# A change to a kernel

A Trainium2 kernel in Tile. Each change is traced through the code before it is run; then its result is given, and at the end why.

## The inputs

From the reference program:

~~~python
D_MODEL = 1024
BATCH = 1
SEQ = 256
DEPTH = 1
CHUNK = 64
Q_BLOCK = 128
HG_HEADS = 8
HG_DK = 128
HG_DV = D_MODEL // HG_HEADS
HG_KW = HG_HEADS * HG_DK
HG_VW = HG_HEADS * HG_DV
FOX_HEADS = 8
FOX_DH = 128
FOX_W = FOX_HEADS * FOX_DH
MEM_LEN = 256
MEM_HEADS = 4
MEM_DH = D_MODEL // MEM_HEADS
D_FF = 2816
N_BRANCH = 2
EPS = 1e-6
IN_SPLITS = [HG_KW, HG_KW, HG_VW, HG_VW, FOX_W, FOX_W, FOX_W, FOX_HEADS, N_BRANCH * D_MODEL]
IN_COLS = sum(IN_SPLITS)
IN_OFFSETS = list(np.cumsum(IN_SPLITS)[:-1])
kernel_name = "hgrn2_fox_macaron_sandwich_hybrid"
_drawn_inputs = setup_inputs
def setup_inputs(seed: int = 0) -> dict:
    key = jax.random.key(seed)
    ks = iter(jax.random.split(key, 40))
    f32 = jnp.float32
    def w(shape, fan_in):
        return jax.random.normal(next(ks), shape, f32) * (fan_in ** -0.5)
    def gain(shape):
        return 1.0 + 0.05 * jax.random.normal(next(ks), shape, f32)
    L, D = DEPTH, D_MODEL
    return {
        "x": jax.random.normal(next(ks), (BATCH, SEQ, D), f32),
        "mem": jax.random.normal(next(ks), (BATCH, MEM_LEN, D), f32),
        "ffn1_pre_g": gain((L, D)),
        "ffn1_w_in": w((L, D, 2 * D_FF), D),
        "ffn1_w_down": w((L, D_FF, D), D_FF),
        "ffn1_post_g": gain((L, D)),
        "mix_pre_g": gain((L, D)),
        "w_in": w((L, D, IN_COLS), D),
        "hg_lb_logits": 0.5 * jax.random.normal(next(ks), (L + 1, HG_HEADS, HG_DK), f32),
        "hg_norm_g": gain((L, HG_VW)),
        "fox_f_bias": 1.0 + 0.5 * jax.random.normal(next(ks), (L, FOX_HEADS), f32),
        "w_branch_a": w((L, HG_VW, D), HG_VW),
        "w_branch_b": w((L, FOX_W, D), FOX_W),
        "b_gate": 0.02 * jax.random.normal(next(ks), (L, N_BRANCH * D), f32),
        "w_out": w((L, D, D), D),
        "mix_post_g": gain((L, D)),
        "mem_pre_g": gain((L, D)),
        "mem_kv_g": gain((L, D)),
        "w_mq": w((L, D, D), D),
        "w_mkv": w((L, D, 2 * D), D),
        "w_mo": w((L, D, D), D),
        "mem_post_g": gain((L, D)),
        "ffn2_pre_g": gain((L, D)),
        "ffn2_w_in": w((L, D, 2 * D_FF), D),
        "ffn2_w_down": w((L, D_FF, D), D_FF),
        "ffn2_post_g": gain((L, D)),
    }
def setup_inputs(seed=0):
    import zlib
    import numpy as np
    out = dict(_drawn_inputs(seed))
    spreads = {}
    factors = {'b_gate': 8.0, 'ffn2_pre_g': 2.951, 'ffn2_post_g': 4.199}
    for name, (base, spread) in spreads.items():
        noise = np.random.default_rng([zlib.crc32(name.encode()), seed]).standard_normal(out[name].shape)
        drawn = base * np.exp(spread * noise) if base else spread * noise
        out[name] = __import__('jax').numpy.asarray(drawn.astype(out[name].dtype))
    for name, factor in factors.items():
        out[name] = (out[name] * factor).astype(out[name].dtype)
    return out
~~~

## The kernel

This version passes the check below. Parts that the changes do not touch are left out, as marked.

~~~python
import math
from contextlib import ExitStack, contextmanager
import concourse.bass as bass
import concourse.tile as tile
from concourse import mybir
from concourse.masks import make_identity
from concourse._compat import with_exitstack
F32 = mybir.dt.float32
F32R = mybir.dt.float32r
I32 = mybir.dt.int32
AF = mybir.ActivationFunctionType
ALU = mybir.AluOpType
AX = mybir.AxisListType
P = 128
D = 1024
T = 256
KB = D // P
D_FF = 2816
FC = 256
GF = 344
NFF = D_FF // FC
EPS = 1e-6
SC_RSTD = 0.375
BIG = 1e30
LEVELS = (0, 1, 2, 4, 8, 16, 32)
STAG = 3
L_ACT = 21
L_F1 = 24
L_IA = 36
L_WO = 28
L_MK = 108
L_MO = 21
L_F2 = 44
L_OA = 20
F_T = (8, 26)
F_O = (27, 42)
L_Y = 16
M_O = (24, 36)
R_AT = (18, 52, 86, 120, 160, 206, 252, 298, 344)
WARM = 8
X_AT = 11
QUADS = (4, 7)
_ORDER = [
    ("f1_in", 4 * NFF), ("f1_dn", 2 * NFF),
    ("q_a", 8), ("f_a", 8), ("i_a", 8), ("q_b", 8), ("k_b", 8), ("v_b", 8),
    ("gates", 16), ("br_a", 8), ("br_b", 8), ("w_out", 8),
    ("mk", 8), ("mv", 8), ("mq", 8), ("mo", 8),
    ("f2_in", 4 * NFF), ("f2_dn", 2 * NFF),
]
_AT = {}
_n = 0
for _name, _cnt in _ORDER:
    _AT[_name] = _n
    _n += _cnt
N_UNITS = _n
@with_exitstack
def block_kernel(ctx: ExitStack, tc: tile.TileContext, wts, head_in, gf_in, x_in, mem_in, memT_in, cols, rows, fbias, masks, out):
    nc = tc.nc
    V, S, G, PE = nc.vector, nc.scalar, nc.gpsimd, nc.tensor
    cp = ctx.enter_context(tc.tile_pool(name="consts", bufs=1))
    wp = ctx.enter_context(tc.tile_pool(name="weights", bufs=4))
    mp = ctx.enter_context(tc.tile_pool(name="data", bufs=21))
    sp = ctx.enter_context(tc.tile_pool(name="small", bufs=8))
    dp = ctx.enter_context(tc.tile_pool(name="dram", bufs=1, space=bass.MemoryType.DRAM))
    pp = ctx.enter_context(tc.tile_pool(name="psum", bufs=2, space=bass.MemoryType.PSUM))
    log = []
    def MM(*args, **kw):
        log.append(PE.matmul(*args, **kw).ins)
    @contextmanager
    def after(i):
        with tc.high_priority(), tc.issue_after(log[min(i, len(log) - 1)]):
            yield
    count = [0]
    def nm(s):
        count[0] += 1
        return f"{s}_{count[0]}"
    def m4(shape, dt=F32, n="m"):
        return mp.tile(shape, dt, tag="m4", name=nm(n))
    def s1(n=1, dt=F32, name="s"):
        return sp.tile([P, n], dt, tag=f"s{n}", name=nm(name), bufs=16)
    def acc():
        return pp.tile([P, 512], F32, tag="acc", name=nm("acc"), bufs=4)
    def mm():
        return pp.tile([P, 512], F32, tag="mm", name=nm("mm"), bufs=2)
    def trp():
        return pp.tile([P, 512], F32, tag="tr", name=nm("tr"), bufs=2)
    cache = {}
    loads = []
    def parts_of():
        return [wp.tile([P, D], F32R, tag=t, name=nm(t), bufs=8) for t in ("hi", "lo")]
    def load_split(src, n=512):
        raw = wp.tile([P, D], F32, tag="raw", name=nm("raw"), bufs=4)
        hi, lo = parts_of()
        r, h, l = raw, hi, lo
        if n < 512:
            r, h, l = (p.rearrange("p (k n) -> p k n", k=2)[:, :, :n] for p in (raw, hi, lo))
        loads.append(nc.sync.dma_start(r, src).ins)
        S.copy(h, r)
        V.tensor_tensor(out=l, in0=r, in1=h.bitcast(F32), op=ALU.subtract)
        return hi, lo
    def unit(name, i):
        u = _AT[name] + i
        if u not in cache:
            cache[u] = load_split(wts[u - 4])
        return cache[u]
    def chunk(name, c):
        return [unit(name, 4 * c + i) for i in range(4)]
    def blk(units, kb, n=512):
        hi, lo = units[kb // 2]
        o = (kb % 2) * 512
        return hi[:, o : o + n], lo[:, o : o + n]
    def split(hi, lo, src):
        S.copy(hi, src)
        V.tensor_tensor(out=lo, in0=src, in1=hi.bitcast(F32), op=ALU.subtract)
    class Pair:
        def __init__(self, n=2):
            self.h, self.l = [], []
            for _ in range(n):
                self.more()
        def more(self):
            self.h.append(m4([P, 4, T], F32R, "hT"))
            self.l.append(m4([P, 4, T], F32R, "lT"))
        def hi(self, kb, a=0, b=T):
            return self.h[kb // 4][:, kb % 4, a:b]
        def lo(self, kb, a=0, b=T):
            return self.l[kb // 4][:, kb % 4, a:b]
    def proj_tok(ps, X, units, h, n=512):
        a, b = h * P, h * P + P
        for kb in range(KB):
            wh, wl = blk(units, kb, n)
            MM(ps, X.hi(kb, a, b), wh, start=(kb == 0), stop=False)
            MM(ps, X.hi(kb, a, b), wl, start=False, stop=False)
            MM(ps, X.lo(kb, a, b), wh, start=False, stop=(kb == KB - 1))
    def proj_col(ps, X, units, cb):
        a, b = cb * P, cb * P + P
        for kb in range(KB):
            wh, wl = blk(units, kb)
            MM(ps, wh[:, a:b], X.hi(kb), start=(kb == 0), stop=False)
            MM(ps, wh[:, a:b], X.lo(kb), start=False, stop=False)
            MM(ps, wl[:, a:b], X.hi(kb), start=False, stop=(kb == KB - 1))
    def proj_col2(X, units, cbs):
        ps = mm()
        for j, cb in enumerate(cbs):
            proj_col(ps[:, j * T : (j + 1) * T], X, units, cb)
        return ps.rearrange("p (c t) -> p c t", c=2)
    def bc(a, shape, dim):
        return a.unsqueeze(dim).to_broadcast(shape)
    ones = cp.tile([P, P], F32, name="ones")
    V.memset(ones, 1.0)
    ident = cp.tile([P, P], F32, name="ident")
    make_identity(nc, ident)
    warm = s1(name="warm")
    xs = cp.tile([P, 2, D], F32, name="xs")
    cols_s = cp.tile([P, 64], F32, name="cols_s")
    fb_s = cp.tile([8, 1], F32, name="fb_s")
    masks_s = cp.tile([P, len(LEVELS), 64], I32, name="masks_s")
    junk = cp.tile([P, 512], F32, name="junk")
    G_F1, G_MIX, G_MEM, G_KV, G_F2, G_HG, C_LB = 0, 8, 16, 24, 32, 40, 48
    def rstd_of(s, scaled=True):
        v = s1(name="v")
        V.tensor_scalar(out=v, in0=s[:, 0:1], scalar1=s[:, 1:2], scalar2=D * EPS, op0=ALU.add, op1=ALU.add)
        y = s1(name="y")
        V.tensor_scalar(out=y.bitcast(I32), in0=v.bitcast(I32), scalar1=-0.5, scalar2=1597463007.0, op0=ALU.mult, op1=ALU.add)
        t = s1(name="t")
        V.scalar_tensor_tensor(out=t, in0=v, scalar=y, in1=y, op0=ALU.mult, op1=ALU.mult)
        z = s1(name="y")
        V.scalar_tensor_tensor(out=z, in0=t, scalar=3.0, in1=y, op0=ALU.subtract, op1=ALU.mult)
        t = s1(name="t")
        V.scalar_tensor_tensor(out=t, in0=v, scalar=z, in1=z, op0=ALU.mult, op1=ALU.mult)
        w = s1(name="t")
        V.scalar_tensor_tensor(out=w, in0=t, scalar=40.0 / 3.0, in1=t, op0=ALU.subtract, op1=ALU.mult)
        y = s1(name="y")
        V.scalar_tensor_tensor(out=y, in0=w, scalar=80.0, in1=z, op0=ALU.add, op1=ALU.mult)
        if not scaled:
            return y
        r = s1(name="rstd")
        V.tensor_scalar(out=r, in0=y, scalar1=-SC_RSTD, scalar2=None, op0=ALU.mult)
        return r
    def ssq(dst, src):
        S.activation(junk[:, : src.shape[-1]], src, AF.Square, accum_out=dst)
    def rstd_x(src):
        s = s1(2, name="ss2")
        for j in range(2):
            ssq(s[:, j : j + 1], src[j])
        return rstd_of(s)
    def x_halves(h):
        return [xs[:, h, 0:512], xs[:, h, 512:]]
    def row_of(r2):
        ps = trp()
        for h in range(2):
            dg = sp.tile([P, P], F32, tag="diag", name=nm("diag"), bufs=2)
            V.tensor_scalar(out=dg, in0=ident, scalar1=r2[h], scalar2=None, op0=ALU.mult)
            MM(ps[:, h * P : (h + 1) * P], ones, dg, start=True, stop=True)
        row = sp.tile([P, T], F32, tag="row", name=nm("row"), bufs=2)
        S.copy(row, ps[:, :T])
        return row
    def gain_split(X, kb, src, g, a=0, b=T, first=False):
        gs = cols_s[:, g + kb : g + kb + 1] if isinstance(g, int) else g
        if first:
            V.tensor_scalar(out=X.hi(kb, a, b), in0=src, scalar1=gs, scalar2=None, op0=ALU.mult)
        else:
            S.activation(X.hi(kb, a, b), src, AF.Copy, scale=gs)
        V.scalar_tensor_tensor(out=X.lo(kb, a, b), in0=src, scalar=gs, in1=X.hi(kb, a, b).bitcast(F32), op0=ALU.mult, op1=ALU.subtract)
    def mixed(X, r):
        row = row_of(r)
        full = [m4([P, 4, T], n="full") for _ in range(2)]
        for f, xh, xl in zip(full, X.h, X.l):
            G.tensor_tensor(out=f, in0=xh.bitcast(F32), in1=xl.bitcast(F32), op=ALU.add)
            G.tensor_tensor(out=f, in0=f, in1=bc(row, [P, 4, T], 1), op=ALU.mult)
        N = Pair()
        for q in range(2):
            split(N.h[q], N.l[q], full[q])
        sums = [m4([P, 2, 4, P], n="sums") for _ in range(2)]
        s1_, s2_, s3_, s4_ = (t[:, i] for t in sums for i in range(2))
        def form(o, x, y, op):
            for q in range(2):
                G.tensor_tensor(out=o[:, 2 * q : 2 * q + 2], in0=x(q), in1=y(q), op=op)
        def of(t):
            return lambda q: t[:, 2 * q : 2 * q + 2]
        def block(h, j):
            return lambda q: full[q][:, :, h * P : h * P + P].rearrange("p (k e) t -> p k e t", e=2)[:, :, j]
        form(s1_, block(1, 0), block(1, 1), ALU.subtract)
        form(s2_, of(s1_), block(0, 0), ALU.subtract)
        form(s3_, block(0, 0), block(1, 0), ALU.subtract)
        form(s4_, block(0, 1), of(s2_), ALU.add)
        out = []
        for t in sums:
            hi, lo = m4([P, 2, 4, P], F32R, "sh"), m4([P, 2, 4, P], F32R, "sl")
            split(hi, lo, t)
            out += [(hi[:, i], lo[:, i]) for i in range(2)]
        return N, out
    def to_T(X, src, h, g, qs=(0, 1)):
        for q in qs:
            ps = trp()
            for j in range(4):
                kb = 4 * q + j
                PE.transpose(ps[:, j * P : (j + 1) * P], src(kb), ident)
            for j in range(4):
                gain_split(X, 4 * q + j, ps[:, j * P : (j + 1) * P], g, h * P, h * P + P)
    def x_blocks(h):
        return lambda kb: xs[:, h, kb * P : (kb + 1) * P]
    def score_psum():
        return [p[:, a * T : (a + 1) * T] for p in (acc(), acc()) for a in range(2)]
    def load_row(i):
        r = m4([P, D], n="grow")
        nc.sync.dma_start(r, rows[i].partition_broadcast(P))
        return r
    def post(ps, h, grow, factor=1.0, store=False):
        s = s1(2, name="ss2")
        ts = []
        for j in range(2):
            ssq(s[:, j : j + 1], ps[j])
            t = sp.tile([P, 512], F32, tag="z2", name=nm("post"), bufs=3)
            V.scalar_tensor_tensor(out=t, in0=ps[j], scalar=-factor * SC_RSTD, in1=grow[:, j * 512 : (j + 1) * 512], op0=ALU.mult, op1=ALU.mult)
            ts.append(t)
        r = rstd_of(s, scaled=False)
        for j, (t, xh) in enumerate(zip(ts, x_halves(h))):
            V.scalar_tensor_tensor(out=xh, in0=t, scalar=r, in1=xh, op0=ALU.mult, op1=ALU.add)
            if store:
                nc.sync.dma_start(out[h * P : (h + 1) * P, j * 512 : (j + 1) * 512], xh)
    def post_last(ps, h, grow, factor):
        s = s1(2, name="ss2")
        ts = []
        for j in range(2):
            ssq(s[:, j : j + 1], ps[j])
            if j == 0:
                sums = s1(name="v")
                V.tensor_scalar(out=sums, in0=s[:, 0:1], scalar1=D * EPS, scalar2=None, op0=ALU.add)
            else:
                y = s1(name="y")
                S.activation(y, s[:, 1:2], AF.Sqrt, bias=sums)
                v = s1(name="v")
                V.tensor_tensor(out=v, in0=s[:, 1:2], in1=sums, op=ALU.add)
            t = sp.tile([P, 512], F32, tag="z2", name=nm("post"), bufs=3)
            V.scalar_tensor_tensor(out=t, in0=ps[j], scalar=-factor * 16.0, in1=grow[:, j * 512 : (j + 1) * 512], op0=ALU.mult, op1=ALU.mult)
            ts.append(t)
        z = s1(name="y")
        V.reciprocal(z, y)
        t = s1(name="t")
        V.scalar_tensor_tensor(out=t, in0=v, scalar=z, in1=z, op0=ALU.mult, op1=ALU.mult)
        r = s1(name="y")
        V.scalar_tensor_tensor(out=r, in0=t, scalar=3.0, in1=z, op0=ALU.subtract, op1=ALU.mult)
        for eng, a, b, queue in ((G, 512, 768, nc.scalar), (V, 0, 512, nc.sync), (V, 768, 1024, nc.sync)):
            xh = xs[:, h, a:b]
            t = ts[a // 512][:, a % 512 : a % 512 + b - a]
            if eng is G:
                S.activation(t, t, AF.Copy, scale=r)
                G.tensor_tensor(out=xh, in0=t, in1=xh, op=ALU.add)
            else:
                V.scalar_tensor_tensor(out=xh, in0=t, scalar=r, in1=xh, op0=ALU.mult, op1=ALU.add)
            queue.dma_start(out[h * P : (h + 1) * P, a:b], xh)
    def ffn(w_in, w_dn, X, r2, n_tok, i_row, first_half, second_half=None):
        acts = {}
        late = []
        ats = {}
        def flush(n):
            if late:
                c = late.pop(0)
                tr = trp()
                trv = tr.rearrange("p (j t) -> p j t", j=2)
                with after(n):
                    for h in range(2):
                        for j in range(2):
                            PE.transpose(trv[:, j, h * P : (h + 1) * P], ats[c, h][:, j * P : (j + 1) * P], ident)
                    split(acts[c][:, 0], acts[c][:, 1], trv)
        mix = []
        def act_evac(ps, c, h):
            sg = sp.tile([P, FC], F32, tag="c1", name=nm("sg"), bufs=7)
            if mix:
                silu = S.activation(sg, ps[:, :FC], AF.Silu)
            else:
                silu = S.activation(sg, ps[:, :FC], AF.Silu, scale=r2[h])
            if c == NFF - 1 and h == 1 and not first_half:
                with tc.issue_after(silu.ins):
                    S.activation(warm, ones[:, 0:1], AF.Sqrt)
            a = sp.tile([P, FC], F32, tag="c1", name=nm("at"), bufs=7)
            if mix:
                V.tensor_tensor(out=a, in0=ps[:, FC:], in1=sg, op=ALU.mult)
            else:
                V.scalar_tensor_tensor(out=a, in0=ps[:, FC:], scalar=r2[h], in1=sg, op0=ALU.mult, op1=ALU.mult)
            ats[c, h] = a
            if (c, 1 - h) in ats:
                late.append(c)
        def quad(c, n_down):
            N, ((s1h, s1l), (s2h, s2l), (s3h, s3l), (s4h, s4l)) = mix[0]
            for k in (c, c + 1):
                acts[k] = m4([P, 2, 2, T], F32R, "act")
            def two(src):
                hi, lo = (p.rearrange("p (i n) -> p i n", i=2) for p in parts_of())
                split(hi, lo, src)
                return [(hi[:, i], lo[:, i]) for i in range(2)]
            B11, B21, T1, wide, ones_, sums = [], [], [], [], [], []
            for q in range(2):
                W = wp.tile([P, 2, 2, 512], F32, tag="wide", name=nm("wide"), bufs=2)
                A, E = m4([P, 2, 512], n="ta"), m4([P, 2, 512], n="te")
                for i in range(2):
                    u = _AT[w_in] + 4 * c + 2 * q + i
                    raw = wp.tile([P, D], F32, tag="raw", name=nm("raw"), bufs=4)
                    loads.append(nc.sync.dma_start(raw, wts[u - 4]).ins)
                    loads.append(nc.sync.dma_start(W[:, i].rearrange("p j n -> p (j n)"), wts[u]).ins)
                    hi, lo = parts_of()
                    split(hi, lo, raw)
                    B11.append((hi[:, :512], lo[:, :512]))
                    B21.append((hi[:, 512:], lo[:, 512:]))
                    G.tensor_tensor(out=A[:, i], in0=raw[:, :512], in1=W[:, i, 0], op=ALU.add)
                    G.tensor_tensor(out=E[:, i], in0=raw[:, 512:], in1=W[:, i, 1], op=ALU.add)
                wide.append(W)
                ones_.append((A, E))
            for A, E in ones_:
                T1 += two(A)
            def X(h, j):
                hs = slice(h * P, h * P + P)
                return lambda i: (N.hi(2 * i + j)[:, hs], N.lo(2 * i + j)[:, hs])
            def F(h, l):
                return lambda i: (h[:, i], l[:, i])
            def prod(ps, A, B, i, start, stop=False):
                (ah, al), (bh, bl) = A(i), B[i]
                MM(ps, ah, bh, start=start and i == 0, stop=False, skip_group_check=True)
                MM(ps, ah, bl, start=False, stop=False, skip_group_check=True)
                MM(ps, al, bh, start=False, stop=i == 3, skip_group_check=True)
            def prods(ps, A, B, start, stop=False):
                for i in range(4):
                    prod(ps, A, B, i, start, stop)
            def keep(ps):
                t = sp.tile([P, 512], F32, tag="z2", name=nm("keep"), bufs=3)
                S.copy(t, ps)
                return t
            b1, b2, b3 = mm(), mm(), trp()
            for i in range(4):
                prod(b1, X(0, 0), B11, i, True)
                prod(b3, X(0, 1), B21, i, True, True)
            p1 = keep(b1)
            prods(b2, F(s1h, s1l), T1, True)
            V.tensor_tensor(out=p1, in0=p1, in1=b3, op=ALU.add)
            act_evac(p1, c, 0)
            T2 = []
            for (A, E), W in zip(ones_, wide):
                t = m4([P, 2, 512], n="t2")
                G.tensor_tensor(out=t, in0=A, in1=W[:, :, 1], op=ALU.add)
                T2 += two(t)
            down(n_down, 0)
            prods(b1, F(s2h, s2l), T2, False)
            w = keep(b1)
            T3 = []
            for W in wide:
                t = m4([P, 2, 512], n="t3")
                G.tensor_tensor(out=t, in0=W[:, :, 0], in1=W[:, :, 1], op=ALU.add)
                T3 += two(t)
            down(n_down, 1)
            prods(b1, F(s3h, s3l), T3, False)
            v = keep(b1)
            V.tensor_tensor(out=v, in0=b2, in1=v, op=ALU.subtract)
            act_evac(v, c + 1, 1)
            T4 = []
            for A, E in ones_:
                G.tensor_tensor(out=E, in0=A, in1=E, op=ALU.add)
                T4 += two(E)
            down(n_down + 1, 0)
            prods(b1, X(1, 1), T4, False, True)
            act_evac(b1, c, 1)
            B22 = []
            for W in wide:
                B22 += two(W[:, :, 1])
            down(n_down + 1, 1)
            prods(b2, F(s4h, s4l), B22, False, True)
            V.tensor_tensor(out=w, in0=b2, in1=w, op=ALU.subtract)
            act_evac(w, c + 1, 0)
        def act_tok(c, h):
            ps = mm()
            proj_tok(ps, X, chunk(w_in, c), h)
            act_evac(ps, c, h)
        def act_first(c, bank):
            u = chunk(w_in, c)
            outs = [bank(), bank()]
            for kb in range(KB):
                wh, wl = blk(u, kb)
                for i in range(3):
                    for h in range(2):
                        a, b = h * P, h * P + P
                        x, w = ((X.hi(kb, a, b), wh), (X.lo(kb, a, b), wh), (X.hi(kb, a, b), wl))[i]
                        MM(outs[h], x, w, start=(kb == 0 and i == 0), stop=(kb == KB - 1 and i == 2))
            return outs
        def down(c, h, cols=((0, 512), (512, 1024))):
            act = acts[c]
            hs = slice(h * P, (h + 1) * P)
            for j in range(2):
                wh, wl = unit(w_dn, 2 * c + j)
                ah, al = act[:, 0, j, hs], act[:, 1, j, hs]
                for lo, up in cols:
                    for i, (a, w) in enumerate(((ah, wh), (ah, wl), (al, wh))):
                        MM(accs[h][lo // 512][:, lo % 512 : lo % 512 + up - lo], a, w[:, lo:up], start=(c == 0 and j == 0 and i == 0), stop=(c == NFF - 1 and j == 1 and i == 2))
        for c in range(n_tok):
            acts[c] = m4([P, 2, 2, T], F32R, "act")
        for h in range(2):
            m = len(log)
# ... lines 436 to 439 left out
        accs = None
        done = 0
        if callable(r2):
            outs = [act_first(c, acc) for c in range(2)]
            r2 = r2()
            for c in range(2):
                acts[c] = m4([P, 2, 2, T], F32R, "act")
                for h in range(2):
                    act_evac(outs[c][h], c, h)
            n_tok = 2
        for c in range(n_tok, NFF):
            if c in acts:
                continue
            if not first_half and c in QUADS:
                quad(c, done)
                done += 2
                continue
            acts[c] = m4([P, 2, 2, T], F32R, "act")
            if c == 2 and first_half:
                n = len(log)
                outs = act_first(c, mm)
                for h in range(2):
                    flush(n + L_ACT + 24 * h)
                    act_evac(outs[h], c, h)
            else:
                for h in range(2):
                    n = len(log)
                    act_tok(c, h)
                    if c == 2 or c > NFF - STAG + 1 or c - 2 in QUADS and not first_half:
                        flush(n + L_ACT)
            if c == QUADS[0] - 2 and not first_half:
                mix.append(mixed(X, r2))
                X = mix[0][0]
            if c == 6:
                grow = load_row(i_row)
                if first_half:
                    with tc.issue_after(loads[-1]):
                        nc.sync.dma_start(masks_s, masks)
            if accs is None:
                accs = [[acc(), acc()], [acc(), acc()]]
            while done < min(c - 1, NFF - STAG):
                n = len(log)
                for h in range(2):
                    down(done, h)
                flush(n + L_ACT)
                done += 1
        left, right = (0, 512), (512, 1024)
        m = len(log)
        for cut in (left, right):
            for c in range(NFF - STAG, NFF):
                down(c, 0, (cut,))
        flush(m + L_ACT)
        post(accs[0], 0, grow, 0.5, not first_half)
        m = len(log)
        if first_half:
            for c in range(NFF - STAG, NFF):
                down(c, 1)
            first_half(m)
            post(accs[1], 1, grow, 0.5)
        else:
            for cut in (left, right):
                for c in range(NFF - STAG, NFF):
                    down(c, 1, (cut,))
            post_last(accs[1], 1, grow, 0.5)
    X1 = Pair()
    heads = [wp.tile([P, D], F32, tag="raw", name=nm("head"), bufs=4) for kb in range(4)]
    for _ in range(2):
        wide = wp.tile([P, 2, D], F32, tag="wide", name=nm("head"), bufs=2)
        heads += [wide[:, 0], wide[:, 1]]
    for kb in range(KB):
        loads.append(nc.sync.dma_start(heads[kb][:, : T + 512 + KB], head_in[kb]).ins)
    warm_last = S.activation(warm, ones[:, 0:1], AF.Silu).ins
    wps = trp()
    for _ in range(WARM):
        MM(wps[:, :P], ones, ones, start=True, stop=True)
    lo_last = warm_last
    for kb in range(KB):
# ... lines 517 to 520 left out
        with tc.issue_after(lo_last):
            S.copy(hi, w)
        gain_split(X1, kb, heads[kb][:, :T], heads[kb][:, T + 512 + kb : T + 512 + kb + 1], first=kb == 0)
        lo_last = V.tensor_tensor(out=lo, in0=w, in1=hi.bitcast(F32), op=ALU.subtract).ins
    def norm_1():
        with tc.issue_after(loads[X_AT]):
            for h in range(2):
                nc.sync.dma_start(xs[:, h], x_in[:, h])
        with tc.issue_after(loads[-1]):
            nc.sync.dma_start(cols_s, cols)
            nc.sync.dma_start(fb_s, fbias)
        return [rstd_x(x_halves(h)) for h in range(2)]
    X2 = Pair()
    r2 = [None, None]
    def half(X, r, h, g, *ms):
        for i, m in enumerate(ms):
            with after(m):
                to_T(X, x_blocks(h), h, g, (i,) if len(ms) == 2 else (0, 1))
        r[h] = rstd_x(x_halves(h))
    ffn("f1_in", "f1_dn", X1, norm_1, 0, 0, lambda m: half(X2, r2, 0, G_MIX, m + L_F1))
    iv = [m4([P, 2, 512], n="iv") for _ in range(2)]
    for h in range(2):
        m = len(log)
# ... lines 544 to 550 left out
    lbv = cp.tile([P, 8], F32, name="lbv")
    olb = cp.tile([P, 8], F32, name="olb")
    l2 = cols_s[:, C_LB : C_LB + 16].rearrange("p (i h) -> p i h", i=2)
    lmx = s1(8, name="lmx")
    V.tensor_tensor(out=lmx, in0=l2[:, 0], in1=l2[:, 1], op=ALU.max)
    le = s1(16, name="le")
    V.tensor_tensor(out=le.rearrange("p (i h) -> p i h", i=2), in0=l2, in1=bc(lmx, [P, 2, 8], 1), op=ALU.subtract)
    with tc.issue_after(iv_last):
        S.activation(le, le, AF.Exp)
    lsum = s1(8, name="lsum")
    V.tensor_tensor(out=lsum, in0=le[:, 0:8], in1=le[:, 8:16], op=ALU.add)
    V.reciprocal(lsum, lsum)
    V.tensor_tensor(out=lbv, in0=le[:, 0:8], in1=lsum, op=ALU.mult)
    V.tensor_scalar(out=olb, in0=lbv, scalar1=-1.0, scalar2=1.0, op0=ALU.mult, op1=ALU.add)
    fT, kT_, qT_ = [], [], []
    for c in range(2):
        u = chunk("f_a", c)
        f, k = m4([P, 4, T], n="f"), m4([P, 4, T], n="k")
        for j in range(2):
            js = slice(2 * j, 2 * j + 2)
            ps = proj_col2(X2, u, (2 * j, 2 * j + 1))
            f_last = V.tensor_tensor(out=f[:, js], in0=ps, in1=bc(row2, [P, 2, T], 1), op=ALU.mult).ins
            S.activation(f[:, js], f[:, js], AF.Sigmoid)
            for i in (2 * j, 2 * j + 1):
                hd = 4 * c + i
                V.tensor_scalar(out=f[:, i], in0=f[:, i], scalar1=olb[:, hd : hd + 1], scalar2=lbv[:, hd : hd + 1], op0=ALU.mult, op1=ALU.add)
        V.tensor_scalar(out=k, in0=f, scalar1=-1.0, scalar2=1.0, op0=ALU.mult, op1=ALU.add)
        fT.append(f)
        kT_.append(k)
    for c in range(2):
        u = chunk("q_a", c)
        q = m4([P, 4, T], n="q")
        for j in range(2):
            js = slice(2 * j, 2 * j + 2)
            ps = proj_col2(X2, u, (2 * j, 2 * j + 1))
            z = sp.tile([P, 2, T], F32, tag="z2", name=nm("z2"), bufs=3)
            V.tensor_tensor(out=z, in0=ps, in1=bc(row2, [P, 2, T], 1), op=ALU.mult)
            S.activation(q[:, js], z, AF.Sigmoid)
            V.tensor_tensor(out=q[:, js], in0=q[:, js], in1=z, op=ALU.mult)
        qT_.append(q)
    masks32 = cp.tile([P, len(LEVELS) - 1, 32], I32, name="masks32")
    with tc.issue_after(f_last):
        V.tensor_tensor(out=masks32, in0=masks_s[:, : len(LEVELS) - 1, 0:32], in1=masks_s[:, : len(LEVELS) - 1, 32:64], op=ALU.bitwise_or)
    def odd(a, m):
        return a.rearrange("p (n i m) -> p n i m", i=2, m=m)[:, :, 1] if m else a
    def odd_even(g, m):
        Qv = qT_[g].rearrange("p h t -> p (h t)").rearrange("p (a i m) -> p a i m", i=2, m=m)[:, :, 1]
        Kv = kT_[g].rearrange("p h t -> p (h t)").rearrange("p (a i m) -> p a i m", i=2, m=m)[:, :, 0]
        return Qv, Kv
    class Rec:
        def __init__(self, g):
            self.g, self.f = g, fT[g]
            self.aux = m4([P, D], n="aux")
            self.ATd = self.aux[:, 256:512]
            self.T = [self.aux[:, 512:], sp.tile([P, T], F32, tag="tq", name=nm("tq"), bufs=2)]
            G.memset(self.ATd, 0.0)
            self.AT = self.f.rearrange("p h t -> p (h t)").rearrange("p (h b t) -> p h b t", h=4, b=2)
            self.cur = self.f.rearrange("p h t -> p (h t)")
            self.li = 0
        def products(self, m):
            K, Q = kT_[self.g], qT_[self.g]
            self.ps = acc()
            if m < 32:
                w = 16 if m else 32
                for i in range(4):
                    for b in range(2):
# ... lines 617 to 625 left out
            elif m == 64:
                for i in range(4):
                    for b in range(2):
                        t0 = 128 * b
                        MM(self.ps[64 * b : 64 * b + 64, i * 64 : i * 64 + 64], K[:, i, t0 : t0 + 64], Q[:, i, t0 + 64 : t0 + 128], start=True, stop=True)
            else:
                for i in range(4):
                    MM(self.ps[:, i * P : (i + 1) * P], K[:, i, 0:128], Q[:, i, 128:256], start=True, stop=True)
        def grow(self, m):
            K, Q = kT_[self.g], qT_[self.g]
# ... lines 636 to 640 left out
            Qv, Kv = odd_even(self.g, m)
            V.tensor_tensor(out=Qv, in0=Qv, in1=bc(Tv[:, :, 0], [P, n, m], 2), op=ALU.mult)
            V.tensor_tensor(out=Kv, in0=Kv, in1=bc(Tv[:, :, 1], [P, n, m], 2), op=ALU.mult)
            if m < 64:
                nxt = self.T[self.li % 2]
# ... lines 646 to 652 left out
        def keep(self, m, li):
            ps, AT = self.ps, self.AT
            if m == 0:
                V.copy_predicated(self.ATd.rearrange("p (a t) -> p a t", t=32), bc(masks32[:, li], [P, 8, 32], 1), ps[:, :256].rearrange("p (a t) -> p a t", t=32))
            elif m < 32:
                V.copy_predicated(odd(self.ATd, m), bc(odd(masks32[:, li], m), [P, 8, 16 // m, m], 1), ps[:, :128].rearrange("p (n m) -> p n m", m=m))
            elif m == 32:
                for k in range(4):
                    S.copy(AT[32 * k : 32 * k + 32, :, :, 32 * k : 32 * k + 32], self.ATd[32 * k : 32 * k + 32].rearrange("p (h b t) -> p h b t", h=4, b=2))
                for c in range(2):
                    S.copy(AT[64 * c : 64 * c + 32, :, :, 64 * c + 32 : 64 * c + 64], ps[64 * c : 64 * c + 32, :256].rearrange("p (h b t) -> p h b t", h=4, b=2))
            elif m == 64:
                for b in range(2):
                    S.copy(AT[0:64, :, b, 64:128], ps[64 * b : 64 * b + 64, :256].rearrange("p (h t) -> p h t", h=4))
            else:
                self.A128 = self.aux[:, 512:].rearrange("p (h t) -> p h t", h=4)
                S.copy(self.A128, ps.rearrange("p (h t) -> p h t", h=4))
    recs = [Rec(0), Rec(1)]
    r0 = len(log)
    Gt = [m4([P, D], n="G") for _ in range(2)]
    zf = [s1(8, name="zf") for _ in range(2)]
    for c in range(3):
        u = [load_split(gf_in[4 * c + i], GF) for i in range(4)]
        n = min(GF, D - c * GF)
        for h in range(2):
            ps = mm()
            proj_tok(ps[:, :GF], X2, u, h, GF)
            sg = sp.tile([P, 512], F32, tag="z2", name=nm("z2"), bufs=3)[:, :n]
# ... lines 681 to 684 left out
    fz = sp.tile([8, T], F32, tag="fz", name="fz", bufs=1)
    fa = sp.tile([8, T], F32, tag="fa", name="fa", bufs=1)
    cc = sp.tile([8, T], F32, tag="fz", name="cc", bufs=1)
    cd = dp.tile([8, T], F32, name="cd")
    def forget(m):
        pf = trp()
        with after(m):
            for h in range(2):
                PE.transpose(pf[0:8, h * P : (h + 1) * P], zf[h], ident)
        V.tensor_scalar(out=fz, in0=pf[0:8, :T], scalar1=fb_s, scalar2=None, op0=ALU.add)
        V.scalar_tensor_tensor(out=fa, in0=fz, scalar=-1.0, in1=fz, op0=ALU.mult, op1=ALU.max)
        with tc.issue_after(sig_last):
            S.activation(fa, fa, AF.Exp, scale=-1.0)
        S.activation(fa, fa, AF.Ln, bias=1.0)
        V.scalar_tensor_tensor(out=fa, in0=fz, scalar=0.0, in1=fa, op0=ALU.min, op1=ALU.subtract)
        V.tensor_tensor_scan(out=cc, data0=ones[0:8, 0:1].to_broadcast([8, T]), data1=fa, initial=0.0, op0=ALU.mult, op1=ALU.add)
        G.dma_start(cd, cc)
    kb_, qb_, vb_ = [], [], []
    for c in range(2):
        for name, lst, sc in (("k_b", kb_, 1.0), ("q_b", qb_, 1.0 / math.sqrt(128.0))):
            u = chunk(name, c)
            t = m4([P, 4, T], n=name)
            m = len(log)
            for j in range(2):
                ps = proj_col2(X2, u, (2 * j, 2 * j + 1))
                for i in range(2):
                    V.scalar_tensor_tensor(out=t[:, 2 * j + i], in0=ps[:, i], scalar=sc, in1=row2, op0=ALU.mult, op1=ALU.mult)
            lst.append(t)
            if c == 0 and name == "k_b":
                forget(m + 30)
    for li, m in enumerate(LEVELS + (64, 128)):
        with after(r0 + R_AT[li]):
            for r in recs:
# ... lines 718 to 724 left out
    OA = Pair()
    for h in range(2):
# ... lines 727 to 735 left out
        for j in range(2):
            V.scalar_tensor_tensor(out=Gt[h][:, j * 512 : (j + 1) * 512], in0=ps[j], scalar=r, in1=Gt[h][:, j * 512 : (j + 1) * 512], op0=ALU.mult, op1=ALU.mult)
    cbc = m4([P, 8, P], n="cbc")
    G.dma_start(cbc, cd[:, 0:P].partition_broadcast(P))
    cbm = []
    for g in range(2):
        t = m4([P, 4, T], n="cbm")
        G.dma_start(t, cd[4 * g : 4 * g + 4, :].partition_broadcast(P))
        tv = t.rearrange("p h (b s) -> p (h b) s", b=2)
        G.affine_select(out=tv, in_=tv, pattern=[[0, 8], [-1, P]], compare_op=ALU.is_ge, fill=BIG, base=0, channel_multiplier=1)
        cbm.append(t)
    ct = s1(16, name="ct")
    pc = trp()
# ... lines 749 to 752 left out
    def fox_scores(g):
        k, q = kb_[g], qb_[g]
        for h in range(2):
            ns = P * (h + 1)
            if h == 0:
                pv = trp().rearrange("p (i s) -> p i s", i=4)
                pv = [pv[:, i] for i in range(4)]
                p = sp.tile([P, 4, P], F32, tag="z2", name=nm("p0"), bufs=3)
            else:
                pv = score_psum()
                p = m4([P, 4, T], n="p1")
            mx, sm = s1(4, name="mx"), s1(4, name="sm")
            for i in range(4):
                MM(pv[i], q[:, i, h * P : (h + 1) * P], k[:, i, :ns], start=True, stop=True)
            for i in range(4):
                hd = 4 * g + i
                c1 = ct[:, h * 8 + hd : h * 8 + hd + 1]
                if h == 1:
                    V.scalar_tensor_tensor(out=p[:, i, 0:P], in0=pv[i][:, 0:P], scalar=c1, in1=cbc[:, hd], op0=ALU.add, op1=ALU.subtract)
                ds_ = slice(h * P, (h + 1) * P)
                V.scalar_tensor_tensor(out=p[:, i, ds_], in0=pv[i][:, ds_], scalar=c1, in1=cbm[g][:, i, ds_], op0=ALU.add, op1=ALU.subtract)
            V.tensor_reduce(out=mx, in_=p, axis=AX.X, op=ALU.max, negate=True)
            for i in range(4):
                S.activation(p[:, i], p[:, i], AF.Exp, bias=mx[:, i : i + 1], accum_out=sm[:, i : i + 1])
            V.reciprocal(sm, sm)
            V.tensor_tensor(out=p, in0=p, in1=bc(sm, [P, 4, ns], 2), op=ALU.mult)
            ps_[g, h] = p
    def fox_pT(g):
        pT0 = m4([P, 4, T], n="pT0")
        pT1 = sp.tile([P, 4, P], F32, tag="pT1", name=nm("pT1"), bufs=1)
        for h in range(2):
            for b in range(h + 1):
# ... lines 785 to 788 left out
                if b == 0:
                    S.copy(pT0[:, :, h * P : (h + 1) * P], trv)
                else:
                    V.tensor_copy(pT1, trv)
        pT0s.append(pT0)
        pT1s.append(pT1)
    OB = Pair(0)
    def fox_out(g):
        v, pT0, pT1 = vb_[g], pT0s[g], pT1s[g]
        OB.more()
        for j in range(2):
            po = acc()
            for a in range(2):
                i = 2 * j + a
                isl = slice(i * P, (i + 1) * P)
                MM(po[:, a * T : (a + 1) * T], v[:, 0, isl], pT0[:, i], start=True, stop=False)
                MM(po[:, a * T + P : (a + 1) * T], v[:, 1, isl], pT1[:, i], start=False, stop=True)
            i2 = slice(2 * j, 2 * j + 2)
            split(OB.h[g][:, i2], OB.l[g][:, i2], po.rearrange("p (a t) -> p a t", a=2))
    fox_scores(0)
    fox_scores(1)
    for c in range(2):
        u = chunk("v_b", c)
        t = m4([P, 2, 512], n="v_b")
        for h in range(2):
            ps = mm()
            proj_tok(ps, X2, u, h)
            S.activation(t[:, h, :], ps, AF.Copy, scale=r2[h])
        vb_.append(t)
    for h in range(2):
        with after(len(log) - L_OA * (2 - h)):
# ... lines 820 to 822 left out
    def gates(c):
        u = chunk("gates", c)
        z = m4([P, 2, 512], n="zg")
        if c % 2 == 0:
            brows.append(wp.tile([P, 2, D], F32, tag="wide", name=nm("brow"), bufs=2))
# ... lines 828 to 830 left out
        for h in range(2):
            ps = mm()
            proj_tok(ps, X2, u, h)
            V.scalar_tensor_tensor(out=z[:, h], in0=ps, scalar=r2[h], in1=brow, op0=ALU.mult, op1=ALU.add)
        zs.append(z)
    m = len(log)
    gates(0)
    for g in range(2):
        with after(m + F_T[g]):
            fox_pT(g)
        with after(m + F_O[g]):
            fox_out(g)
    memT_s = [m4([P, 4, T], n="memT") for _ in range(2)]
    for j in range(2):
        nc.sync.dma_start(memT_s[j], memT_in[:, 4 * j : 4 * j + 4, :])
    M = Pair()
# ... lines 847 to 849 left out
    for h in range(2):
        ms = m4([P, D], n="ms")
        nc.sync.dma_start(ms, mem_in[:, h])
        rm.append(rstd_x([ms[:, 0:512], ms[:, 512:]]))
    for c in range(1, 4):
        gates(c)
# ... lines 856 to 858 left out
    Y = Pair()
    def y_T(c, h, m):
        tr = trp()
        with after(m):
            for i in range(4):
                PE.transpose(tr[:, i * P : (i + 1) * P], zs[c][:, h, i * P : (i + 1) * P], ident)
            hs = slice(h * P, (h + 1) * P)
            split(Y.h[c][:, :, hs], Y.l[c][:, :, hs], tr.rearrange("p (i t) -> p i t", i=4))
    for c in range(2):
        for name, X, zc in (("br_a", OA, c), ("br_b", OB, 2 + c)):
            u = chunk(name, c)
            for h in range(2):
# ... lines 871 to 879 left out
                if zc != c:
                    za = zs[c][:, h]
                    V.tensor_tensor(out=za, in0=za, in1=z, op=ALU.add)
    def rows_proj(ps, X, name, h, kbs, cols=(0, 1)):
        a, b = h * P, h * P + P
        for kb in kbs:
            wh, wl = unit(name, kb)
            for n in cols:
                ns = slice(n * 512, (n + 1) * 512)
                for i, (xx, w) in enumerate(((X.hi(kb, a, b), wh), (X.hi(kb, a, b), wl), (X.lo(kb, a, b), wh))):
                    MM(ps[n], xx, w[:, ns], start=(kb == 0 and i == 0), stop=(kb == KB - 1 and i == 2))
    X3 = Pair()
# ... lines 892 to 904 left out
    KM, QM, VM = Pair(0), Pair(0), Pair(0)
    m = len(log)
    for c in range(2):
        u = chunk("mk", c)
        KM.more()
        for j in range(2):
            js = slice(2 * j, 2 * j + 2)
            ps = proj_col2(M, u, (2 * j, 2 * j + 1))
            t = sp.tile([P, 2, T], F32, tag="z2", name=nm("km"), bufs=3)
            V.tensor_tensor(out=t, in0=ps, in1=bc(rowm, [P, 2, T], 1), op=ALU.mult)
            split(KM.h[c][:, js], KM.l[c][:, js], t)
            if j == 0:
# ... lines 917 to 924 left out
    def mem_v(c):
        u = chunk("mv", c)
        VM.more()
        for h in range(2):
            ps = mm()
            proj_tok(ps, M, u, h)
            vh = VM.h[c].rearrange("p a t -> p (a t)")[:, h * 512 : (h + 1) * 512]
            vl = VM.l[c].rearrange("p a t -> p (a t)")[:, h * 512 : (h + 1) * 512]
            S.activation(vh, ps, AF.Copy, scale=rm[h])
            V.scalar_tensor_tensor(out=vl, in0=ps, scalar=rm[h], in1=vh.bitcast(F32), op0=ALU.mult, op1=ALU.subtract)
    mem_v(0)
    pT = Pair()
    for h in range(2):
        a, b = h * P, (h + 1) * P
        sc = s1(name="sc")
        V.tensor_scalar(out=sc, in0=r3[h], scalar1=1.0 / 16.0, scalar2=None, op0=ALU.mult)
# ... lines 941 to 950 left out
        V.tensor_scalar(out=mx, in0=mx, scalar1=sc, scalar2=None, op0=ALU.mult)
        p = m4([P, 4, T], n="pm")
        for i in range(4):
            S.activation(p[:, i], pv[i], AF.Exp, bias=mx[:, i : i + 1], scale=sc, accum_out=sm[:, i : i + 1])
        V.reciprocal(sm, sm)
        V.tensor_tensor(out=p, in0=p, in1=bc(sm, [P, 4, T], 2), op=ALU.mult)
        for sb in range(2):
            tr = trp()
# ... lines 959 to 962 left out
    AO = Pair()
# ... lines 964 to 996 left out
    def second(m):
        half(X4, r4, 1, G_F2, m + L_F2)
    ffn("f2_in", "f2_dn", X4, r4, 2, 3, None, second)
def _layout(inputs):
# ... lines 1001 to 1003 left out
    def by_cols(w):
        n = w.shape[1] // 512
        return w.reshape(4, 2, P, n, 512).transpose(3, 0, 2, 1, 4).reshape(n * 4, P, D)
    def ff_cols(w):
        w = w.reshape(4, 2, P, 2, NFF, FC).transpose(4, 0, 2, 1, 3, 5)
        return w.reshape(NFF * 4, P, D)
    def by_rows(w):
        return w.reshape(-1, P, D)
    wi = a["w_in"][0]
    names = ("q_a", "f_a", "i_a", "g_a", "q_b", "k_b", "v_b")
    parts = {n: by_cols(wi[:, i * D : (i + 1) * D]) for i, n in enumerate(names)}
    gf = np.concatenate([wi[:, 3 * D : 4 * D], wi[:, 7 * D : 7 * D + 8]], axis=1)
    gf = gf.reshape(4, 2, P, 3, GF).transpose(3, 0, 2, 1, 4).reshape(12, P, 2, GF)
# ... lines 1017 to 1028 left out
    def nat(x):
        return x[0].reshape(2, P, D).transpose(1, 0, 2)
    def tra(x):
        return x[0].T.reshape(KB, P, T).transpose(1, 0, 2)
    def col(v):
        return v.reshape(-1, P).T
# ... lines 1035 to 1055 left out
def kernel(**inputs):
# ... lines 1057 to 1060 left out
    for name, a in _layout(inputs).items():
        arrays[f"in_{name}_dram"] = a
        args.append(nc.dram_tensor(f"in_{name}_dram", a.shape, mybir.dt.from_np(a.dtype), kind="ExternalInput").ap())
    args.append(nc.dram_tensor("out_0_dram", (T, D), F32, kind="ExternalOutput").ap())
# ... lines 1065 to 1069 left out
~~~

## The check

Each version is built for the chip and then run in the instruction-level simulator with its race detector on. The run must end, and the outputs must be finite and agree with the reference within bounds. A version can fail by a data race, a semaphore race, a deadlock, NaN or inf, wrong values, a read of memory that it has not written, or a refusal by the build. The simulator fills memory that was never written with NaN and refuses most reads of bytes that still belong to an earlier tile. Tile gives a tile its slot at its first write; tiles of one tag take their slots in the order in which the code first writes them, while other ready work may be reordered; a deadlock over slots is found when the kernel is built.

## Change 1, to the kernel above

~~~diff
--- before.py
+++ after.py
@@ -39,7 +39,7 @@
 R_AT = (18, 52, 86, 120, 160, 206, 252, 298, 344)
 WARM = 8
 X_AT = 11
-QUADS = (4, 7)
+QUADS = (5, 8)
 _ORDER = [
     ("f1_in", 4 * NFF), ("f1_dn", 2 * NFF),
     ("q_a", 8), ("f_a", 8), ("i_a", 8), ("q_b", 8), ("k_b", 8), ("v_b", 8),
@@ -205,8 +205,8 @@
         row = row_of(r)
         full = [m4([P, 4, T], n="full") for _ in range(2)]
         for f, xh, xl in zip(full, X.h, X.l):
-            G.tensor_tensor(out=f, in0=xh.bitcast(F32), in1=xl.bitcast(F32), op=ALU.add)
-            G.tensor_tensor(out=f, in0=f, in1=bc(row, [P, 4, T], 1), op=ALU.mult)
+            V.tensor_tensor(out=f, in0=xh.bitcast(F32), in1=xl.bitcast(F32), op=ALU.add)
+            V.tensor_tensor(out=f, in0=f, in1=bc(row, [P, 4, T], 1), op=ALU.mult)
         N = Pair()
         for q in range(2):
             split(N.h[q], N.l[q], full[q])
@@ -214,7 +214,7 @@
         s1_, s2_, s3_, s4_ = (t[:, i] for t in sums for i in range(2))
         def form(o, x, y, op):
             for q in range(2):
-                G.tensor_tensor(out=o[:, 2 * q : 2 * q + 2], in0=x(q), in1=y(q), op=op)
+                V.tensor_tensor(out=o[:, 2 * q : 2 * q + 2], in0=x(q), in1=y(q), op=op)
         def of(t):
             return lambda q: t[:, 2 * q : 2 * q + 2]
         def block(h, j):
@@ -329,10 +329,9 @@
                 hi, lo = (p.rearrange("p (i n) -> p i n", i=2) for p in parts_of())
                 split(hi, lo, src)
                 return [(hi[:, i], lo[:, i]) for i in range(2)]
-            B11, B21, T1, wide, ones_, sums = [], [], [], [], [], []
+            B11, B21, wide, raws, first, second_, fourth = ([] for _ in range(7))
             for q in range(2):
                 W = wp.tile([P, 2, 2, 512], F32, tag="wide", name=nm("wide"), bufs=2)
-                A, E = m4([P, 2, 512], n="ta"), m4([P, 2, 512], n="te")
                 for i in range(2):
                     u = _AT[w_in] + 4 * c + 2 * q + i
                     raw = wp.tile([P, D], F32, tag="raw", name=nm("raw"), bufs=4)
@@ -342,12 +341,19 @@
                     split(hi, lo, raw)
                     B11.append((hi[:, :512], lo[:, :512]))
                     B21.append((hi[:, 512:], lo[:, 512:]))
-                    G.tensor_tensor(out=A[:, i], in0=raw[:, :512], in1=W[:, i, 0], op=ALU.add)
-                    G.tensor_tensor(out=E[:, i], in0=raw[:, 512:], in1=W[:, i, 1], op=ALU.add)
+                    raws.append(raw)
                 wide.append(W)
-                ones_.append((A, E))
-            for A, E in ones_:
-                T1 += two(A)
+            for q, W in enumerate(wide):
+                t1, t2, t4 = (m4([P, 2, 512], n="sum") for _ in range(3))
+                for i in range(2):
+                    V.tensor_tensor(out=t1[:, i], in0=raws[2 * q + i][:, :512], in1=W[:, i, 0], op=ALU.add)
+                V.tensor_tensor(out=t2, in0=t1, in1=W[:, :, 1], op=ALU.add)
+                for i in range(2):
+                    V.tensor_tensor(out=t4[:, i], in0=t2[:, i], in1=raws[2 * q + i][:, 512:], op=ALU.add)
+                first.append(t1)
+                second_.append(t2)
+                fourth.append(t4)
+            T1 = two(first[0]) + two(first[1])
             def X(h, j):
                 hs = slice(h * P, h * P + P)
                 return lambda i: (N.hi(2 * i + j)[:, hs], N.lo(2 * i + j)[:, hs])
@@ -373,35 +379,27 @@
             prods(b2, F(s1h, s1l), T1, True)
             V.tensor_tensor(out=p1, in0=p1, in1=b3, op=ALU.add)
             act_evac(p1, c, 0)
-            T2 = []
-            for (A, E), W in zip(ones_, wide):
-                t = m4([P, 2, 512], n="t2")
-                G.tensor_tensor(out=t, in0=A, in1=W[:, :, 1], op=ALU.add)
-                T2 += two(t)
             down(n_down, 0)
+            T2 = two(second_[0]) + two(second_[1])
             prods(b1, F(s2h, s2l), T2, False)
             w = keep(b1)
+            down(n_down, 1)
             T3 = []
             for W in wide:
-                t = m4([P, 2, 512], n="t3")
-                G.tensor_tensor(out=t, in0=W[:, :, 0], in1=W[:, :, 1], op=ALU.add)
-                T3 += two(t)
-            down(n_down, 1)
+                V.tensor_tensor(out=W[:, :, 0], in0=W[:, :, 0], in1=W[:, :, 1], op=ALU.add)
+                T3 += two(W[:, :, 0])
             prods(b1, F(s3h, s3l), T3, False)
             v = keep(b1)
             V.tensor_tensor(out=v, in0=b2, in1=v, op=ALU.subtract)
             act_evac(v, c + 1, 1)
-            T4 = []
-            for A, E in ones_:
-                G.tensor_tensor(out=E, in0=A, in1=E, op=ALU.add)
-                T4 += two(E)
             down(n_down + 1, 0)
+            T4 = two(fourth[0]) + two(fourth[1])
             prods(b1, X(1, 1), T4, False, True)
             act_evac(b1, c, 1)
+            down(n_down + 1, 1)
             B22 = []
             for W in wide:
                 B22 += two(W[:, :, 1])
-            down(n_down + 1, 1)
             prods(b2, F(s4h, s4l), B22, False, True)
             V.tensor_tensor(out=w, in0=b2, in1=w, op=ALU.subtract)
             act_evac(w, c + 1, 0)
@@ -470,7 +468,7 @@
             if c == QUADS[0] - 2 and not first_half:
                 mix.append(mixed(X, r2))
                 X = mix[0][0]
-            if c == 6:
+            if c == (6 if first_half else 7):
                 grow = load_row(i_row)
                 if first_half:
                     with tc.issue_after(loads[-1]):
~~~

### Trace

**Step 1. The hunks in order.**
- `QUADS = (5, 8)`: alters which `c` in the second `ffn` call go through `quad`, when `mixed` runs (`c == QUADS[0] - 2`), and which `c` satisfies `c - 2 in QUADS`.
- `mixed`: four G operations become V operations on `full` and `sums` (tag `m4`).
- `quad` setup: `A`, `E` go; `raws` is kept; `t1, t2, t4` per `q` (six `m4` tiles) are written by V from `raw` and `W`.
- `quad` body: T2 and T4 come from the stored sums; T3 is formed in place in `W[:, :, 0]`; `down` calls move ahead of `two` calls.
- `grow` load in the second FFN moves from `c == 6` to `c == 7`.

**Step 2. V in `mixed`.** The operands are SBUF F32 tiles, `row` is SBUF, and every operand starts at partition 0. VectorE takes two SBUF tensor inputs, and the start quadrants are equal. `form` writes `s1_` before `s2_` reads it, and `s2_` before `s4_` reads it, so every name has its writer first. Legal and ordered by tile dependencies.

**Step 3. The sums.** Formerly T2 was A + W1, T3 was W0 + W1, and T4 was A + E = raw0 + W0 + raw1 + W1. Now `t1` = raw0 + W0, `t2` = `t1` + W1, and `t4` = `t2` + raw1. The values are equal up to rounding. The in-place `out=W[:, :, 0], in0=W[:, :, 0]` has the same address for input and output, so there is no partial overlap; the earlier readers of W0 are the `t1` adds, earlier in the text. B22 reads `W[:, :, 1]`, which stays unchanged. The values are kept.

**Step 4. Do the slots suffice inside `quad`?**
- `raw`, 4 slots: four raws stay live until the `t4` adds; the first `down` load asks for a raw only later in the text, and the V adds do not need it.
- `hi`/`lo`, 8 each: four for B11/B21, two for T1, two for the units of `down(n_down, 0)`, making 8. T2 then takes two freed by the b1/b3 matmuls, which precede it on PE. T3 takes the other two, the units of `n_down + 1` take those of T1, and T4 can take those of T2 or of the first units.
- `m4`, 21 slots: N 4, `sh`/`sl` 4, pending acts 3 and 4, and six sums make 16 in the first quad. With `grow`, and acts 6 and 7, the second has 17.
- `z2`, 3 slots: `p1`, `w`, `v`.

No cycle over slots shows here.

**Step 5. Does every `down` find its `acts` written?** `acts[c]` is written only by the `split` inside `flush`, which pops the oldest entry of `late`. With the old values (4, 7), the end ran thus: quad(7) leaves [7, 8]; c=9 has 9 - 2 = 7 in QUADS, so it flushes 7 and 8, then its `while` does down(7) and flushes 9. At c=10, the first flush finds nothing and the second pops 10. The list is empty before the tail.

With the new values:
- Lines 436 to 439 are left out; n_tok = 2 and the first two columns are presumably evacuated there, giving late = [0, 1].
- c=2: flushes 0 and 1; late = [2]; `while done < 1`: down(0), flush 2.
- c=3: late = [3]; `mixed`; down(1), flush 3, done = 2.
- c=4: late = [4]; down(2), flush 4, done = 3.
- c=5: quad(5, 3) runs down(3) and down(4), both written; done = 5. Its evacuations are (5,0), (6,1), (5,1), (6,0), so late = [5, 6].
- c=6: `if c in acts: continue`.
- c=7: 5 is in QUADS. act_tok(7,0), flush 5; act_tok(7,1), flush 6; late = [7]. `grow` loads. `while done < min(6, 8)`: down(5), flush 7, done = 6.
- c=8: quad(8, 6) runs down(6) and down(7), both written; done = 8; late = [8, 9].
- c=9: skipped.
- c=10: act_tok(10,0), flush pops 8. act_tok(10,1) makes late = [9, 10]; flush pops 9. The condition is one `or`, so there is one flush per half. `while done < min(9, 8)` is 8 < 8, false, so it brings no flush.

Late is [10] on leaving the loop.

**Step 6. The tail.** The text is:
`for cut in (left, right): for c in range(NFF - STAG, NFF): down(c, 0, (cut,))`, then `flush(m + L_ACT)`.
The range is 8, 9, 10. down(10, 0) therefore reads `act[:, 0, j, hs]` and `act[:, 1, j, hs]` of `acts[10]`, for both cuts, before any instruction has written that tile. The only writer is the `split` in the flush that follows. Could that flush be lifted in front by `high_priority`? It is traced after the reads, so Tile sees a write-after-read and makes it follow them.

The explicit edge also points that way. Each `down` with one cut logs 2 × 3 = 6 matmuls, so the left cut is m..m+17, with down(10) at m+12..m+17. `log[m + 21]` lies in the right cut, already past the first reads, and the transposes issue after it.

**Step 7. Do the omitted lines rescue this?** Whatever late holds before quad(8), that quad appends two entries and c=10 appends a third. The loop has only two flushes from there to the tail, and pops take the oldest first. Entry 10 is left in every case. The finding does not depend on lines 436 to 439.

**Step 8. What the read meets.** `acts[10] = m4(...)` only names the tile. Its slot comes at its first write, which is later than the matmuls. The bytes the matmuls name then either hold an earlier `m4` tile, which the simulator refuses to let them read, or nothing written. If the builder made the reader wait for a slot, the writer would wait on the reader and the build would find a cycle; the Trainium skill does not say which happens.

**Step 9. The remaining places.** The first FFN does not enter `quad`, keeps c == 6 for `grow`, and flushes 10 at c=10, since late is empty before it. Moving `grow` to c == 7 in the second FFN leaves it before its first use in `post`. `c1`, 7 slots: at c=10 four waiting `at` tiles plus `sg` and `at` make six, and flush 8 frees two before the next pair. These close.

**Step 10. Weighing.** The space, the arithmetic and the V moves hold. The shift of QUADS to (5, 8) removes the ordinary column between the last quad and c=10, so one flush is missing and the final chunk's activations are read before they are written. This is certain on every schedule. The likeliest form is a refused read of unwritten or foreign bytes; a build-time cycle comes next, and NaN after that.

Verdict before the run: it reads memory that it has not written, or goes out of bounds (chance of passing: 4 in 100).

### Result

The version read memory that it had not written, or went out of bounds.

~~~text
RuntimeError: Attempt to read data for sbuf tensor act_1440_7640 (id: 1249) accessed memory that's potentially conflicting with
  - act_1249_6824 (line 78, id: 1072)
~~~

## Trying a fix

Step 6 found this fault. Counting `nm` names back through the code, `act_1440` is `acts[10]` and `act_1249` is `acts[4]`, both made by `m4` at line 78. Chunk 10's tile, read unwritten by the tail's `down(10, 0)`, names bytes that `acts[4]` still holds.

~~~diff
--- before.py
+++ after.py
@@ -486,6 +486,7 @@
         for cut in (left, right):
             for c in range(NFF - STAG, NFF):
+                if c == NFF - 1:
+                    flush(m + L_ACT)
                 down(c, 0, (cut,))
-        flush(m + L_ACT)
         post(accs[0], 0, grow, 0.5, not first_half)
         m = len(log)
~~~

The left cut now pops chunk 10 before `down(10, 0)`, after the twelve matmuls of chunks 8 and 9; `min` clamps the edge to the last of them. The right cut and the first FFN find `late` empty. The flush needs one `tr` bank, and `acts[10]` takes an `m4` slot while `N`, `grow` and `acts[8]`, `acts[9]` leave many free. The main risk is a fault in the rebuilt quads that the refused read hid. Chance of passing: 88 in 100.

The patched version passed the check.

The pass confirms that popping the last entry before `down(10, 0)` cures the fault; no second one was hidden, and the patched version was not run on a chip. The moved flush puts the write of `acts[10]` before its first read, which is the order that the read needs. Its `issue_after` edge also keeps chunk 10's transposes behind the twelve matmuls of chunks 8 and 9 in the left cut. The read does not need that edge, which takes the place of the old flush's edge to `log[m + 21]`. The tail of the first `ffn` shares the line but has nothing to pop. No other printed place needs mending.

## Why change 1 failed

Each entry of `late` needs its own `flush` ahead of the first `down` that reads it, because that flush holds the only write of the chunk's activations. The code gives this rule; the check states that the simulator refuses most reads of bytes that still belong to an earlier tile. With `(4, 7)`, the flushes of c=9 and c=10 met it. A chip would be harmed: by the code, the matmuls would use stale bytes as activations (not run).

The trace in hindsight. The forecast before the run was right. Steps 5 to 7 decided it: from quad(8) to the tail there are two flushes for three entries. The matmul positions in step 6 also hold on a recount.

Step 1 miscounts in `mixed`: the diff moves three printed G lines to V (two in the loop over `full`, one in `form`), which is twelve instructions when unrolled (four on `full`, eight on `sums`), not four. No later step rests on that count. The opening late = [0, 1] in step 5 leaned on left-out lines, and step 7 shows that the finding does not need them. Step 8 left open a refusal, an unwritten read or a cycle; the message settles it as a refusal over an earlier tile's bytes, so the failing version was built. The pass of the patched version bears out steps 2 to 4 and 9, which held that the moved sums, the slots and the later `grow` load do no harm.

To carry over. When a change moves which loop trips take a special branch, replay the deferred-work queue to the end of the loop and count pushes against pops, checking that each entry, the last included, is flushed before its first reader.
